# Projection groups that start before all input tiles are ready: matmul order, waits on the split operand, and placement of the norm steps

A Trainium2 kernel in raw Bass, reviewed for correctness before it was run.

## The reference

~~~python
import math
import jax, jax.numpy as jnp
from jax import lax
import numpy as np
D_MODEL = 1024
BATCH = 1
SEQ = 256
DEPTH = 1
MLA_HEADS = 8
MLA_Q_RANK = 384
MLA_KV_RANK = 256
MLA_NOPE = 64
MLA_ROPE = 32
MLA_V = 64
MLA_SCALE = 1.0 / math.sqrt(MLA_NOPE + MLA_ROPE)
ROPE_THETA = 10000.0
FOX_HEADS = 8
FOX_DIM = 64
FOX_SCALE = 1.0 / math.sqrt(FOX_DIM)
D_FF = 2816
CONV_WIDTH = 3
BLOCK_Q = 128
EPS = 1e-6
N_ADA = 6
IN_SPLITS = (
    MLA_Q_RANK,
    MLA_KV_RANK,
    MLA_ROPE,
    FOX_HEADS * FOX_DIM,
    FOX_HEADS * FOX_DIM,
    FOX_HEADS * FOX_DIM,
    FOX_HEADS,
    D_MODEL,
    D_MODEL,
)
D_IN = sum(IN_SPLITS)
IN_OFFSETS = tuple(int(v) for v in np.cumsum(IN_SPLITS)[:-1])
def rmsnorm(x, g):
    xf = x.astype(jnp.float32)
    y = xf * lax.rsqrt(jnp.mean(xf * xf, axis=-1, keepdims=True) + EPS)
    return (y * g.astype(jnp.float32)).astype(x.dtype)
def rope(x, positions):
    r = x.shape[-1]
    inv_freq = ROPE_THETA ** (-jnp.arange(0, r, 2, dtype=jnp.float32) / r)
    ang = positions.astype(jnp.float32)[..., None] * inv_freq
    cos = jnp.cos(ang)[:, :, None, :]
    sin = jnp.sin(ang)[:, :, None, :]
    xf = x.astype(jnp.float32)
    x1, x2 = xf[..., : r // 2], xf[..., r // 2:]
    out = jnp.concatenate([x1 * cos - x2 * sin, x2 * cos + x1 * sin], axis=-1)
    return out.astype(x.dtype)
def causal_block_attention(q, k, v, scale, log_cum=None):
    b, s, h, dk = q.shape
    nb = s // BLOCK_Q
    idx = jnp.arange(nb)
    qb = q.reshape(b, nb, BLOCK_Q, h, dk).transpose(1, 0, 2, 3, 4)
    key_pos = jnp.arange(s)
    if log_cum is not None:
        f_keys = log_cum.transpose(0, 2, 1)
        fb = log_cum.reshape(b, nb, BLOCK_Q, h).transpose(1, 0, 2, 3)
        xs = (idx, qb, fb)
    else:
        xs = (idx, qb)
    def one_block(args):
        i, qi = args[0], args[1]
        logits = jnp.einsum('bqhd,bkhd->bhqk', qi, k,
                            preferred_element_type=jnp.float32) * scale
        if log_cum is not None:
            fi = args[2].transpose(0, 2, 1)
            logits = logits + (fi[..., :, None] - f_keys[:, :, None, :])
        q_pos = i * BLOCK_Q + jnp.arange(BLOCK_Q)
        mask = key_pos[None, :] <= q_pos[:, None]
        logits = jnp.where(mask[None, None], logits, -jnp.inf)
        p = jax.nn.softmax(logits, axis=-1)
        return jnp.einsum('bhqk,bkhd->bqhd', p.astype(v.dtype), v)
    out = lax.map(one_block, xs)
    return out.transpose(1, 0, 2, 3, 4).reshape(b, s, h, v.shape[-1])
def hybrid_mixer(h, positions, w_in, q_norm_g, w_uq, kv_norm_g, w_ukv, b_forget,
                 w_o_mla, w_o_fox, w_out):
    b, s, _ = h.shape
    proj = h @ w_in
    cq, ckv, k_rope, fq, fk, fv, f_logit, g_mla, g_fox = jnp.split(proj, IN_OFFSETS, axis=-1)
    q = (rmsnorm(cq, q_norm_g) @ w_uq).reshape(b, s, MLA_HEADS, MLA_NOPE + MLA_ROPE)
    q_nope, q_rope = q[..., :MLA_NOPE], q[..., MLA_NOPE:]
    kv = (rmsnorm(ckv, kv_norm_g) @ w_ukv).reshape(b, s, MLA_HEADS, MLA_NOPE + MLA_V)
    k_nope, v_mla = kv[..., :MLA_NOPE], kv[..., MLA_NOPE:]
    q_rope = rope(q_rope, positions)
    k_rope = rope(k_rope[:, :, None, :], positions)
    q_mla = jnp.concatenate([q_nope, q_rope], axis=-1)
    k_mla = jnp.concatenate(
        [k_nope, jnp.broadcast_to(k_rope, (b, s, MLA_HEADS, MLA_ROPE))], axis=-1)
    o_mla = causal_block_attention(q_mla, k_mla, v_mla, MLA_SCALE).reshape(b, s, MLA_HEADS * MLA_V)
    log_f = jax.nn.log_sigmoid(f_logit.astype(jnp.float32) + b_forget.astype(jnp.float32))
    f_cum = jnp.cumsum(log_f, axis=1)
    o_fox = causal_block_attention(
        fq.reshape(b, s, FOX_HEADS, FOX_DIM), fk.reshape(b, s, FOX_HEADS, FOX_DIM),
        fv.reshape(b, s, FOX_HEADS, FOX_DIM), FOX_SCALE, f_cum).reshape(b, s, FOX_HEADS * FOX_DIM)
    y = jax.nn.sigmoid(g_mla) * (o_mla @ w_o_mla) + jax.nn.sigmoid(g_fox) * (o_fox @ w_o_fox)
    return y @ w_out
def conv_ffn(h, w_up, conv_w, conv_b, w_down):
    s = h.shape[1]
    u = h @ w_up
    up = jnp.pad(u, ((0, 0), (CONV_WIDTH - 1, 0), (0, 0)))
    u = conv_b + sum(conv_w[j] * up[:, j:j + s] for j in range(CONV_WIDTH))
    gate, val = u[..., :D_FF], u[..., D_FF:]
    return (jax.nn.silu(gate) * val) @ w_down
def modulate(hn, shift, scale):
    return hn * (1.0 + scale[:, None, :]) + shift[:, None, :]
def first_inputs(seed: int = 0) -> dict:
    key = jax.random.key(seed)
    ks = jax.random.split(key, 24)
    nrm = lambda k, shape, fan: jax.random.normal(k, shape, jnp.float32) * (fan ** -0.5)
    L = DEPTH
    x = jax.random.normal(ks[0], (BATCH, SEQ, D_MODEL), jnp.float32)
    c = jax.random.normal(ks[1], (BATCH, D_MODEL), jnp.float32)
    offsets = jax.random.randint(ks[2], (BATCH, 1), 0, 4096, dtype=jnp.int32)
    positions = offsets + jnp.arange(SEQ, dtype=jnp.int32)[None, :]
    return {
        "x": x,
        "c": c,
        "positions": positions,
        "w_ada": 0.5 * nrm(ks[3], (L, D_MODEL, N_ADA * D_MODEL), D_MODEL),
        "b_ada": 0.01 * jax.random.normal(ks[4], (L, N_ADA * D_MODEL), jnp.float32),
        "norm_mix_g": 1.0 + 0.1 * jax.random.normal(ks[5], (L, D_MODEL), jnp.float32),
        "w_in": nrm(ks[6], (L, D_MODEL, D_IN), D_MODEL),
        "q_norm_g": 1.0 + 0.1 * jax.random.normal(ks[7], (L, MLA_Q_RANK), jnp.float32),
        "w_uq": nrm(ks[8], (L, MLA_Q_RANK, MLA_HEADS * (MLA_NOPE + MLA_ROPE)), MLA_Q_RANK),
        "kv_norm_g": 1.0 + 0.1 * jax.random.normal(ks[9], (L, MLA_KV_RANK), jnp.float32),
        "w_ukv": nrm(ks[10], (L, MLA_KV_RANK, MLA_HEADS * (MLA_NOPE + MLA_V)), MLA_KV_RANK),
        "b_forget": jax.random.uniform(ks[11], (L, FOX_HEADS), jnp.float32, 1.0, 6.0),
        "w_o_mla": nrm(ks[12], (L, MLA_HEADS * MLA_V, D_MODEL), MLA_HEADS * MLA_V),
        "w_o_fox": nrm(ks[13], (L, FOX_HEADS * FOX_DIM, D_MODEL), FOX_HEADS * FOX_DIM),
        "w_out": nrm(ks[14], (L, D_MODEL, D_MODEL), D_MODEL),
        "norm_ffn_g": 1.0 + 0.1 * jax.random.normal(ks[15], (L, D_MODEL), jnp.float32),
        "w_up": nrm(ks[16], (L, D_MODEL, 2 * D_FF), D_MODEL),
        "conv_w": nrm(ks[17], (L, CONV_WIDTH, 2 * D_FF), CONV_WIDTH),
        "conv_b": 0.01 * jax.random.normal(ks[18], (L, 2 * D_FF), jnp.float32),
        "w_down": nrm(ks[19], (L, D_FF, D_MODEL), D_FF),
        "norm_final_g": 1.0 + 0.1 * jax.random.normal(ks[20], (D_MODEL,), jnp.float32),
    }
def first_block(x, c, positions, w_ada, b_ada, norm_mix_g, w_in, q_norm_g, w_uq, kv_norm_g,
              w_ukv, b_forget, w_o_mla, w_o_fox, w_out, norm_ffn_g, w_up, conv_w, conv_b,
              w_down, norm_final_g):
    c_act = jax.nn.silu(c)
    for l in range(DEPTH):
        ada = c_act @ w_ada[l] + b_ada[l]
        sh_m, sc_m, g_m, sh_f, sc_f, g_f = jnp.split(ada, N_ADA, axis=-1)
        h = modulate(rmsnorm(x, norm_mix_g[l]), sh_m, sc_m)
        mix = hybrid_mixer(h, positions, w_in[l], q_norm_g[l], w_uq[l], kv_norm_g[l], w_ukv[l],
                           b_forget[l], w_o_mla[l], w_o_fox[l], w_out[l])
        x = x + g_m[:, None, :] * mix
        h = modulate(rmsnorm(x, norm_ffn_g[l]), sh_f, sc_f)
        x = x + g_f[:, None, :] * conv_ffn(h, w_up[l], conv_w[l], conv_b[l], w_down[l])
    return rmsnorm(x, norm_final_g)
DEPTH_2 = 2
N_MIXERS = 2
DIFF_HEADS = 8
DIFF_HEAD_DIM = D_MODEL // DIFF_HEADS // 2
MOBA_HEADS = 16
MOBA_HEAD_DIM = D_MODEL // MOBA_HEADS
MOBA_BLOCK = 256
MOBA_TOPK = 3
D_FF_2 = 4 * D_MODEL
Q_BLOCK = 128
MOBA_Q_CHUNK = 32
RMS_EPS = 1e-6
NEG_INF = -1e30
N_DIFF_LAYERS = (DEPTH_2 + N_MIXERS - 1) // N_MIXERS
def alibi_slopes(n_heads):
    return np.array([2.0 ** (-8.0 * (h + 1) / n_heads) for h in range(n_heads)], dtype=np.float32)
def lambda_init_fn(layer_idx):
    return 0.8 - 0.6 * math.exp(-0.3 * layer_idx)
def rmsnorm_2(x, g):
    xf = x.astype(jnp.float32)
    y = xf * lax.rsqrt(jnp.mean(xf * xf, axis=-1, keepdims=True) + RMS_EPS) * g.astype(jnp.float32)
    return y.astype(x.dtype)
def squared_relu_mlp(h, w1, w2):
    return jnp.square(jax.nn.relu(h @ w1)) @ w2
def diff_attention(h, w_in, w_out, lam_params, subln_w, lam_init):
    B, T, _ = h.shape
    H, d = DIFF_HEADS, DIFF_HEAD_DIM
    q, k, v = jnp.split(h @ w_in, 3, axis=-1)
    q = q.reshape(B, T, H, 2, d).transpose(3, 0, 2, 1, 4)
    kf = k.reshape(B, T, H, 2, d).transpose(3, 0, 2, 1, 4).astype(jnp.float32)
    v = v.reshape(B, T, H, 2 * d).transpose(0, 2, 1, 3)
    lf = lam_params.astype(jnp.float32)
    lam = jnp.exp(jnp.sum(lf[0] * lf[1])) - jnp.exp(jnp.sum(lf[2] * lf[3])) + lam_init
    slopes = jnp.asarray(alibi_slopes(H))
    kpos = jnp.arange(T)
    scale = d ** -0.5
    def block(i):
        t0 = i * Q_BLOCK
        qb = lax.dynamic_slice_in_dim(q, t0, Q_BLOCK, axis=3).astype(jnp.float32)
        s = jnp.einsum('mbhqd,mbhkd->mbhqk', qb, kf) * scale
        dist = (t0 + jnp.arange(Q_BLOCK))[:, None] - kpos[None, :]
        bias = -slopes[:, None, None] * dist.astype(jnp.float32)
        s = jnp.where(dist >= 0, s + bias, NEG_INF)
        p = jax.nn.softmax(s, axis=-1)
        a = p[0] - lam * p[1]
        return jnp.einsum('bhqk,bhke->bhqe', a.astype(v.dtype), v)
    o = lax.map(block, jnp.arange(T // Q_BLOCK))
    o = o.transpose(1, 0, 3, 2, 4).reshape(B, T, H, 2 * d)
    o = rmsnorm_2(o, subln_w) * (1.0 - lam_init)
    return o.reshape(B, T, H * 2 * d) @ w_out
def moba_attention(h, w_in, w_out):
    B, T, _ = h.shape
    H, dh, BLK, QC = MOBA_HEADS, MOBA_HEAD_DIM, MOBA_BLOCK, MOBA_Q_CHUNK
    q, k, v = jnp.split(h @ w_in, 3, axis=-1)
    q = q.reshape(B, T, H, dh).transpose(0, 2, 1, 3)
    k = k.reshape(B, T, H, dh).transpose(0, 2, 1, 3)
    v = v.reshape(B, T, H, dh).transpose(0, 2, 1, 3)
    NB = -(-T // BLK)
    pad = NB * BLK - T
    kp = jnp.pad(k, ((0, 0), (0, 0), (0, pad), (0, 0)))
    vp = jnp.pad(v, ((0, 0), (0, 0), (0, pad), (0, 0)))
    kb = kp.reshape(B, H, NB, BLK, dh)
    vb = vp.reshape(B, H, NB, BLK, dh)
    kmean = jnp.mean(kb.astype(jnp.float32), axis=3)
    K_SEL = min(MOBA_TOPK, NB)
    slopes = jnp.asarray(alibi_slopes(H))
    scale = dh ** -0.5
    bi = jnp.arange(B)[:, None, None, None]
    hi = jnp.arange(H)[None, :, None, None]
    def chunk(c):
        t0 = c * QC
        j = t0 // BLK
        qc = lax.dynamic_slice_in_dim(q, t0, QC, axis=2).astype(jnp.float32)
        qpos = t0 + jnp.arange(QC)
        gate = jnp.einsum('bhqd,bhnd->bhqn', qc, kmean)
        gate = jnp.where(jnp.arange(NB) < j, gate, NEG_INF)
        _, idx = lax.top_k(gate, K_SEL)
        valid = jnp.arange(K_SEL) < j
        s0 = j * BLK
        k_own = lax.dynamic_slice_in_dim(kp, s0, BLK, axis=2).astype(jnp.float32)
        v_own = lax.dynamic_slice_in_dim(vp, s0, BLK, axis=2)
        d_own = (qpos[:, None] - (s0 + jnp.arange(BLK))[None, :]).astype(jnp.float32)
        sc_own = jnp.einsum('bhqd,bhkd->bhqk', qc, k_own) * scale - slopes[:, None, None] * d_own
        sc_own = jnp.where(d_own >= 0, sc_own, NEG_INF)
        k_sel = kb[bi, hi, idx]
        v_sel = vb[bi, hi, idx]
        sel_pos = idx[..., None] * BLK + jnp.arange(BLK)
        d_sel = (qpos[None, None, :, None, None] - sel_pos).astype(jnp.float32)
        sc_sel = (jnp.einsum('bhqd,bhqkld->bhqkl', qc, k_sel.astype(jnp.float32)) * scale
                  - slopes[None, :, None, None, None] * d_sel)
        sc_sel = jnp.where(valid[:, None], sc_sel, NEG_INF)
        sc = jnp.concatenate([sc_own, sc_sel.reshape(B, H, QC, K_SEL * BLK)], axis=-1)
        p = jax.nn.softmax(sc, axis=-1)
        p_own = p[..., :BLK].astype(v.dtype)
        p_sel = p[..., BLK:].reshape(B, H, QC, K_SEL, BLK).astype(v.dtype)
        return (jnp.einsum('bhqk,bhkd->bhqd', p_own, v_own)
                + jnp.einsum('bhqkl,bhqkld->bhqd', p_sel, v_sel))
    o = lax.map(chunk, jnp.arange(T // QC))
    o = o.transpose(1, 0, 3, 2, 4).reshape(B, T, H * dh)
    return o @ w_out
def second_inputs(seed: int = 0) -> dict:
    key = jax.random.key(seed)
    ks = jax.random.split(key, 10)
    f32 = jnp.float32
    x = jax.random.normal(ks[0], (BATCH, SEQ, D_MODEL), f32)
    attn_norm = 1.0 + 0.02 * jax.random.normal(ks[1], (DEPTH_2, D_MODEL), f32)
    w_in = jax.random.normal(ks[2], (DEPTH_2, D_MODEL, 3 * D_MODEL), f32) * D_MODEL ** -0.5
    w_out = jax.random.normal(ks[3], (DEPTH_2, D_MODEL, D_MODEL), f32) * D_MODEL ** -0.5
    diff_lambda = 0.1 * jax.random.normal(ks[4], (N_DIFF_LAYERS, 4, DIFF_HEAD_DIM), f32)
    diff_subln = 1.0 + 0.02 * jax.random.normal(ks[5], (N_DIFF_LAYERS, 2 * DIFF_HEAD_DIM), f32)
    mlp_norm = 1.0 + 0.02 * jax.random.normal(ks[6], (DEPTH_2, D_MODEL), f32)
    w_ff1 = jax.random.normal(ks[7], (DEPTH_2, D_MODEL, D_FF_2), f32) * D_MODEL ** -0.5
    w_ff2 = jax.random.normal(ks[8], (DEPTH_2, D_FF_2, D_MODEL), f32) * D_FF_2 ** -0.5
    final_norm = 1.0 + 0.02 * jax.random.normal(ks[9], (D_MODEL,), f32)
    return {"x": x, "attn_norm": attn_norm, "w_in": w_in, "w_out": w_out,
            "diff_lambda": diff_lambda, "diff_subln": diff_subln, "mlp_norm": mlp_norm,
            "w_ff1": w_ff1, "w_ff2": w_ff2, "final_norm": final_norm}
def second_block(x, attn_norm, w_in, w_out, diff_lambda, diff_subln, mlp_norm, w_ff1, w_ff2, final_norm):
    h = x
    for i in range(DEPTH_2):
        hn = rmsnorm_2(h, attn_norm[i])
        if i % N_MIXERS == 0:
            li = i // N_MIXERS
            m = diff_attention(hn, w_in[i], w_out[i], diff_lambda[li], diff_subln[li], lambda_init_fn(i))
        else:
            m = moba_attention(hn, w_in[i], w_out[i])
        h = h + m
        h = h + squared_relu_mlp(rmsnorm_2(h, mlp_norm[i]), w_ff1[i], w_ff2[i])
    return rmsnorm_2(h, final_norm)
def setup_inputs(seed=0):
    out = dict(first_inputs(seed))
    for name, value in second_inputs(seed + 1).items():
        if name != "x":
            out[name + "_2"] = value
    return out
def reference(
    x, c, positions, w_ada, b_ada, norm_mix_g, w_in, q_norm_g, w_uq, kv_norm_g, w_ukv, b_forget,
    w_o_mla, w_o_fox, w_out, norm_ffn_g, w_up, conv_w, conv_b, w_down, norm_final_g,
    attn_norm_2, w_in_2, w_out_2, diff_lambda_2, diff_subln_2, mlp_norm_2, w_ff1_2, w_ff2_2,
    final_norm_2,
):
    x = first_block(
        x, c, positions, w_ada, b_ada, norm_mix_g, w_in, q_norm_g, w_uq, kv_norm_g, w_ukv,
        b_forget, w_o_mla, w_o_fox, w_out, norm_ffn_g, w_up, conv_w, conv_b, w_down,
        norm_final_g,
    )
    return second_block(
        x, attn_norm_2, w_in_2, w_out_2, diff_lambda_2, diff_subln_2, mlp_norm_2, w_ff1_2,
        w_ff2_2, final_norm_2,
    )
_drawn_inputs = setup_inputs
def setup_inputs(seed=0):
    import zlib
    import numpy as np
    out = dict(_drawn_inputs(seed))
    spreads = {}
    factors = {'b_ada': 3.546,
     'norm_mix_g': 2.904,
     'q_norm_g': 8.0,
     'kv_norm_g': 3.516,
     'conv_b': 8.0,
     'diff_subln_2': 3.583,
     'mlp_norm_2': 2.708,
     'final_norm_2': 2.737}
    for name, (base, spread) in spreads.items():
        noise = np.random.default_rng([zlib.crc32(name.encode()), seed]).standard_normal(out[name].shape)
        drawn = base * np.exp(spread * noise) if base else spread * noise
        out[name] = __import__('jax').numpy.asarray(drawn.astype(out[name].dtype))
    for name, factor in factors.items():
        out[name] = (out[name] * factor).astype(out[name].dtype)
    return out
~~~

## The kernel before

This version passed the check below.

Parts that the change does not touch are left out, as marked.

~~~python
import math
from contextlib import ExitStack
import numpy as np
import concourse.bass as bass
from concourse import mybir
from concourse.alu_op_type import AluOpType as ALU
F32 = mybir.dt.float32
F32R = mybir.dt.float32r
I32 = mybir.dt.int32
ACT = mybir.ActivationFunctionType
T = 256
D = 1024
CH = 2048
EPS = 1e-6
NEG = -1e30
BIG = 3e38
MLA_SCALE = 1.0 / math.sqrt(96.0)
SCALE64 = 0.125
LAM_INIT = 0.8 - 0.6 * math.exp(0.0)
TWO_PI = 2.0 * math.pi
MAGIC = 12582912.0
C1 = 6.28125
C2 = float(np.float32(np.round((TWO_PI - C1) * 2.0**18) / 2.0**18))
C3 = float(np.float32(TWO_PI - C1 - C2))
RAW = 4
HL = 3
COLS = {}
# ... lines 28 to 38 left out
NCOL = _columns()
QKV_ORDER = (0, 4, 1, 5, 8, 2, 6, 9, 3, 7, 10, 11)
# ... lines 41 to 59 left out
USED = {"uq": 1536}
# ... lines 61 to 70 left out
class Program:
# ... lines 72 to 75 left out
    def op(self, engine, waits, issue, signal=None, by=1):
# ... lines 77 to 84 left out
        if signal not in self.sems:
            self.sems[signal] = self.ctx.enter_context(self.nc.semaphore(signal))
# ... lines 87 to 101 left out
def _build(nc, ctx, wall, wada, smalls, pos, xt, masks, lam4, alibi8, alibi16, out):
    def sb(name, shape, dt=F32):
        return ctx.enter_context(nc.sbuf_tensor(name, shape, dt))
    P = Program(nc, ctx)
# ... lines 106 to 109 left out
    X = sb("X", [128, 8, T])
# ... lines 111 to 114 left out
    QM = sb("QM", [128, 8, T])
    KM = sb("KM", [128, 8, T])
    with ExitStack() as first:
        QF, KF = (first.enter_context(nc.sbuf_tensor(name, [128, 8, T], F32)) for name in ("QF", "KF"))
    whi.append(sb("whi3", [128, CH], F32R))
    wlo.append(sb("wlo3", [128, CH], F32R))
    V = sb("V", [128, 2, 1024])
    GA = sb("GA", [128, 16, T])
    ACC = sb("ACC", [128, 1024])
    SQ = sb("SQ", [128, 4, T])
    COS = sb("COS", [128, T])
    SIN = sb("SIN", [128, T])
    PB = sb("PB", [128, 4, 384])
    PT = sb("PT", [128, 4, 384])
    TT = sb("TT", [128, 2, T])
    RB = sb("RB", [128, 2, T])
    ID = sb("ID", [128, 128])
    TRI = sb("TRI", [128, T])
    ONES = sb("ONES", [128, 128])
    SM = sb("SM", [128, NCOL])
    ADA = sb("ADA", [128, 48])
    GS = sb("GS", [128, 16])
    CA = sb("CA", [128, 8])
    GC = sb("GC", [128, 8])
    ST = sb("ST", [128, 10])
    RS = sb("RS", [128, 8])
    NM = sb("NM", [128, 8])
    LM = sb("LM", [128, 6])
    SW = sb("SW", [128, 1])
    LV = sb("LV", [128, 256])
    PS = ctx.enter_context(nc.psum_tensor("PS", [128, 8, 512], F32))
# ... lines 146 to 208 left out
    def ada_sum(cb, acc):
        b = gbank()
        for j in range(8):
            t = op("tensor", [acc, ones] + bank_free[b], lambda e, j=j, b=b: e.matmul(
                PS[:, b, j:j + 1], ACC[:, j * 128:(j + 1) * 128], ONES[:, 0:1],
                start=True, stop=True), "t_ada" if j == 7 else None)
        ada_free[:] = [t]
        tok = op("vector", [t, small], lambda e, b=b, cb=cb: e.tensor_tensor(
# ... lines 217 to 221 left out
    def steps(n):
        while n and ada0_steps:
            ada0_steps.pop(0)()
            n -= 1
    ada0_rows = ((1, 2), (2, 2), (2, 1), (2, 1))
    def ada0_products(p, half):
# ... lines 228 to 230 left out
        for k in range(ada0_rows[p][half]):
            c = CA[:, 4 * half + k:4 * half + k + 1]
            ada0_tok[("pe", j)] = op("tensor", [here, cact] + bank_free[row], lambda e, k=k, c=c: e.matmul(
                PS[0:1, row, :], c, src[:, k * 512:k * 512 + 512], start=half == 0 and k == 0, stop=False), "t_arow")
    def ada0_add(p, half):
        j = 2 * p + half
# ... lines 237 to 239 left out
        def step(k):
            w = src[:, k * 512:k * 512 + 512]
            c = CA[:, 4 * half + k:4 * half + k + 1]
            if half == 0 and k == n:
                free = [ada0_tok[("sum", p - 2)]] if p >= 2 else []
                t = op("vector", [here, cact] + free, lambda e: e.tensor_scalar(a, w, c, None, ALU.mult), "v_ada")
# ... lines 246 to 250 left out
    def ada0_sum(p):
        a = ACC[:, (p % 2) * 512:(p % 2) * 512 + 512]
        row = 4 + p % 2
        t = op("tensor", [ada0_tok[("v", p)], ones], lambda e: e.matmul(
            PS[0:1, row, :], ONES[:, 0:1], a, start=False, stop=True), "t_arow")
        ada0_tok[("sum", p)] = t
        r = op("scalar", [t], lambda e: e.activation(
# ... lines 258 to 260 left out
    def ada0_total(p):
        b = 6 + p % 2
        for q in range(4):
            m = op("tensor", [ada0_tok[("row", p)], mk] + bank_free[b], lambda e, q=q: e.transpose(
                PS[:, b, q:q + 1], PBf[0:1, (p % 2) * 512 + q * 128:(p % 2) * 512 + q * 128 + 128], ID[0:1, 0:1]),
                "t_ada" if q == 3 else None)
        two = lambda x, at: x[:, at + 2 * p:at + 2 * p + 2]
        op("vector", [m, small], lambda e: e.tensor_tensor(
            two(ADA, 0), PS[:, b, 0:2], two(SM, COLS["b_ada"]), ALU.add), None)
# ... lines 270 to 274 left out
    def take_weight(i, n, kind):
# ... lines 276 to 291 left out
        raw_free[i] = [lo_tok[n][1]]
    def weight_wait(n, last_col):
        half = (last_col - 1) // (CH // 2)
        return [hi_tok[n][half], lo_tok[n][half]]
    def take_next():
# ... lines 297 to 302 left out
        st["next"] = i + 1
        if i >= 2 and i + RAW < len(items):
            load(i + RAW)
    def ensure(n):
        while st["next"] < len(items) and max(hi_tok, default=-1) < n:
            take_next()
    bank_free = {b: [] for b in range(8)}
    rot = {"banks": [0, 1, 2, 3], "at": 0}
    def gbank():
        b = rot["banks"][rot["at"] % len(rot["banks"])]
        rot["at"] += 1
        return b
    def mm_begin(key):
# ... lines 316 to 321 left out
    def refill(n):
        if ada_late and ada_late[0][0] <= n:
            ada_late.pop(0)[1]()
        ensure(n + HL + (n + HL + 1 >= more_from))
        if chores:
            chores.pop(0)()
    def mm_T(n, kts, ncols, nt, dst, waits, xh, xl, xk, first=True, last=True, share=False, signal=None):
        slot = place(n)
        w0 = list(waits)
        tok = None
        for k in range(kts):
            wh = whi[slot][:, k * ncols + nt * 128:k * ncols + nt * 128 + 128]
            wl = wlo[slot][:, k * ncols + nt * 128:k * ncols + nt * 128 + 128]
            a, b = xh[:, xk(k), :], xl[:, xk(k), :]
            ww = (w0 if k == 0 else []) + weight_wait(n, k * ncols + nt * 128 + 128) + xwait(xk(k))
            def go(e, wh=wh, wl=wl, a=a, b=b, k=k):
                e.matmul(dst, wh, a, start=first and k == 0, stop=False, skip_group_check=share)
                e.matmul(dst, wh, b, start=False, stop=False, skip_group_check=share)
                return e.matmul(dst, wl, a, start=False, stop=last and k == kts - 1, skip_group_check=share)
            tok = op("tensor", ww, go, signal if k == kts - 1 else None)
        return tok
    def mm_N(n, kts, ncols, c0, nc_, dst, half, waits, xh, xl, xk, signal=None):
        slot = place(n)
        tok = None
        for k in range(kts):
            wh = whi[slot][:, k * ncols + c0:k * ncols + c0 + nc_]
            wl = wlo[slot][:, k * ncols + c0:k * ncols + c0 + nc_]
            a, b = (x[:, xk(k), half * 128:half * 128 + 128] for x in (xh, xl))
            ww = (list(waits) if k == 0 else []) + weight_wait(n, k * ncols + c0 + nc_) + xwait(xk(k))
            def go(e, wh=wh, wl=wl, a=a, b=b, k=k):
                e.matmul(dst, a, wh, start=k == 0, stop=False)
                e.matmul(dst, b, wh, start=False, stop=False)
                return e.matmul(dst, a, wl, start=False, stop=k == kts - 1)
            tok = op("tensor", ww, go, signal if k == kts - 1 else None)
        return tok
    xready = {}
    def xwait(k):
        return xready.get(k, [])
    heads = {"all": [], "scored": 0, "scaled": 0, "turned": 0, "valued": 0}
# ... lines 361 to 363 left out
    def middle():
        n, hs = dict(heads), heads["all"]
        if n["valued"] < n["turned"] and hs[n["valued"]][0]():
            hs[n["valued"]][1][3]()
            heads["valued"] += 1
        if post:
            post.pop(0)()
        if n["turned"] < n["scaled"] and n["turned"] - heads["valued"] < 2:
            hs[n["turned"]][1][2]()
            heads["turned"] += 1
        if n["scored"] < len(hs) and n["scored"] - heads["turned"] < 2:
            hs[n["scored"]][1][0]()
            heads["scored"] += 1
    def after():
        if post:
            post.pop(0)()
        if heads["scaled"] < heads["scored"]:
            heads["all"][heads["scaled"]][1][1]()
            heads["scaled"] += 1
    def advance():
        middle()
        after()
    def flush():
        while heads["valued"] < len(heads["all"]) or post:
            advance()
    def arriving(tiles):
        def hook(k):
            if k:
                advance()
            while k not in tiles:
                advance()
            xready[k] = tiles[k]
        return hook
    def chunk_T(key, x, evac, kts=8, ncols=256, pairs=1, xk=lambda k: k, mid=True, fill=True):
        xh, xl = x
        n = mm_begin(key)
        for pr in range(pairs):
            b = gbank()
            fr = list(bank_free[b])
            mm_T(n, kts, ncols, 2 * pr, PS[:, b, 0:T], fr, xh, xl, xk)
            if pr == 0 and mid:
                middle()
            tok = mm_T(n, kts, ncols, 2 * pr + 1, PS[:, b, T:2 * T], [], xh, xl, xk, signal="t_mm")
            if pr == pairs - 1:
                mm_end(n, tok)
            evac(pr, b, tok)
        after()
        if fill:
            refill(n)
    def together(keys, x, evacs, hook=None):
        xh, xl = x
        ns = [mm_begin(key) for key in keys]
        bs = [gbank() for _ in keys]
        order = [(0, 0), (0, 1), (1, 0), (1, 1)] + [(k, 2) for k in range(2) if len(keys) > 2]
        order += [(k, c) for k in range(2, 6) for c in range(len(keys))]
        order += [(k, c) for c in range(len(keys)) for k in (6, 7)]
        for k, c in order:
            if hook and c == 0:
                hook(k)
            n, b = ns[c], bs[c]
            slot = place(n)
            for nt in range(2):
                at = k * 256 + nt * 128
                wh, wl = whi[slot][:, at:at + 128], wlo[slot][:, at:at + 128]
                dst = PS[:, b, nt * T:nt * T + T]
                def go(e, wh=wh, wl=wl, dst=dst, k=k, nt=nt):
                    e.matmul(dst, wh, xh[:, k, :], start=k == 0 and nt == 0, stop=False, skip_group_check=True)
                    e.matmul(dst, wh, xl[:, k, :], start=False, stop=False, skip_group_check=True)
                    return e.matmul(dst, wl, xh[:, k, :], start=False, stop=k == 7, skip_group_check=True)
                tok = op("tensor", bank_free[b] + weight_wait(n, at + 128) + xwait(k), go,
                         "t_mm" if k == 7 and nt == 1 else None)
            if k == 7:
                mm_end(n, tok)
        three = len(ns) > 2
        for c, (b, evac) in enumerate(zip(bs, evacs)):
            evac(0, b, mm_tok[chunk_no[keys[c]]])
            if three and c == 0:
                refill(ns[0])
                refill(ns[1])
        after()
        if not three:
            for n in ns:
                refill(n)
    sq_free = {i: [] for i in range(4)}
    rb_free = {0: [], 1: []}
    def total(b, c0, parts):
        for i, (tile, waits) in enumerate(parts):
            for half in range(2):
                t = op("tensor", [ones] + list(waits) + bank_free[b], lambda e, i=i, tile=tile, half=half: e.matmul(
                    PS[:, b, c0 + half:c0 + half + 1], tile[:, half * 128:half * 128 + 128], ONES[:, 0:1],
                    start=i == 0 and half == 0, stop=i == len(parts) - 1, skip_group_check=True), "t_sq")
        return t
    def root(b, c0, n, tok, dim, dst, free=()):
        t = op("scalar", [tok, small] + list(free), lambda e: e.activation(
            dst, PS[:, b, c0:c0 + n], ACT.Sqrt, bias=col("eps"), scale=1.0 / dim), "a_sqrt")
        return op("vector", [t], lambda e: e.reciprocal(dst, dst), "v_rec")
    def spread(b, c0, src, n, tok):
        for h in range(n):
            t = op("tensor", [tok, mk], lambda e, h=h: e.matmul(
                PS[:, b, c0 + 128 * h:c0 + 128 * h + 128], src[:, h:h + 1].to_broadcast([128, 128]), ID[:, :],
                start=True, stop=True), "t_row" if h == n - 1 else None)
        return t
    def inverse_rms(b, tok, dim, cols, r):
        u = root(b, 0, 2, tok, dim, cols)
        def finish(copy=True):
            t = spread(b, 256, cols, 2, u)
            if not copy:
# ... lines 471 to 489 left out
    def square_pair(g):
# ... lines 491 to 494 left out
        if g in (1, 2):
            t = op("vector", [s], lambda e: e.tensor_tensor(fl(SQ, 2), fl(SQ, 2), fl(SQ, 0), ALU.add), "v_sq")
            sq_free[0] = sq_free[1] = nrm["acc"] = [t]
        elif g == 3:
            nrm["last"] = [s]
    def total_squares(b, c0):
# ... lines 501 to 547 left out
    ANG = PTf[:, 0:256]
# ... lines 549 to 551 left out
    def rotary(dst, cosine):
        KR, RR = (PTf[:, a + 512 * cosine:a + 512 * cosine + 256] for a in (256, 512))
# ... lines 554 to 566 left out
        return steps, lambda e: e.activation(dst[:, :], RR, ACT.Sin)
    both = [rotary(COS, True), rotary(SIN, False)]
    t = [ang, ang]
    while both[0][0]:
# ... lines 571 to 581 left out
    def warm(n):
        for _ in range(n):
            op("tensor", [ones], lambda e: e.matmul(PS[:, 0, 0:128], ONES[:, :], ONES[:, :], start=True, stop=True), None)
    warm(32)
    x_tok.update({k: xin for k in range(8)})
    for g in range(4):
        square_pair(g)
    ensure(0)
    rot["at"] = 1
    sb0 = gbank()
    t = total_squares(sb0, 0)
    rx = inverse_rms(sb0, t, D, ST[:, 0:2], 0)
    ada0_products(0, 0)
    ada0_add(0, 0)
    steps(4)
    ensure(1)
    rx = rx()
    def lam():
        for i in range(2):
            t = op("vector", [lam_in], lambda e, i=i: e.tensor_tensor_reduce(
                PTf[:, 1024 + i * 64:1088 + i * 64], LV[:, i * 128:64 + i * 128], LV[:, 64 + i * 128:128 + i * 128],
                1.0, 0.0, ALU.mult, ALU.add, LM[:, i:i + 1]), "v_lam")
        t = op("scalar", [t], lambda e: e.activation(LM[:, 2:4], LM[:, 0:2], ACT.Exp), "a_lam")
        t = op("vector", [t], lambda e: e.scalar_tensor_tensor(
            LM[:, 4:5], LM[:, 2:3], LAM_INIT, LM[:, 3:4], ALU.add, ALU.subtract), "v_lam")
        w = op("vector", [small], lambda e: e.tensor_scalar(SW[:, :], col("subln"), 1.0 - LAM_INIT, None, ALU.mult), "v_lam")
        return t, w
    H = (Hh, Hl)
    def next_tile(k):
        if k % 2 == 1:
            return
        p = k // 2
        def tiles(p):
            for i in (2 * p, 2 * p + 1):
                sl = i % 2
                t = op("scalar", [gs_tok[i], xn[i]] + tt_free.get(sl, []), lambda e, i=i, sl=sl: e.activation(
                    TT[:, sl, :], QM[:, i, :], ACT.Identity, scale=GS[:, i:i + 1], bias=ADA[:, i:i + 1]), "a_x")
                steps(1)
                h, lo = split(Hh[:, i, :], Hl[:, i, :], TT[:, sl, :], [t])
                tt_free[sl] = [lo]
                xready[i] = [h, lo]
        def follow(p):
            if p < 3:
                ada0_products(p + 1, 0)
                ada0_add(p + 1, 0)
                steps(4)
            ada0_total(p)
            if p < 3:
                ada0_add(p + 1, 1)
            tiles(p)
        if p == 0:
            ada0_products(0, 1)
            ada0_add(0, 1)
            steps(4)
# ... lines 636 to 663 left out
    FK = V[:, 0, 0:256]
# ... lines 665 to 723 left out
    VF, VM = V[:, :, 512:1024], V[:, :, 0:512]
    def chunk_N(key, x, evac):
# ... lines 726 to 728 left out
        middle()
        tok = mm_N(n, 8, 256, 0, 256, PS[:, b, 256:512], 1, [], x[0], x[1], lambda k: k, signal="t_mm")
        mm_end(n, tok)
        evac(b, tok)
# ... lines 733 to 782 left out
    def scores(heads):
        st_, vt_ = {}, {}
        for slot, q, k, waits, bias, scale in heads:
            b = 4 + slot % 2
            op("tensor", list(waits) + s_free.get(b, []), lambda e, b=b, q=q, k=k: e.matmul(
                PS[:, b, 0:128], q[:, 0:128], k[:, 0:128], start=True, stop=True), None)
            st_[slot] = op("tensor", [], lambda e, b=b, q=q, k=k: e.matmul(
                PS[:, b, 128:384], q[:, 128:256], k[:, 0:256], start=True, stop=True), "t_s")
        for slot, q, k, waits, bias, scale in heads:
            b = 4 + slot % 2
# ... lines 793 to 817 left out
    def turn(slot):
        b = 6 + slot % 2
        for j in range(3):
            t = op("tensor", [a_tok[slot], mk] + t_free.get(b, []), lambda e, j=j: e.transpose(
                PS[:, b, j * 128:j * 128 + 128], PB[:, slot, j * 128:j * 128 + 128], ID[:, :]),
                "t_t" if j == 2 else None)
# ... lines 824 to 828 left out
    def values(slot, v, dst, waits):
        op("tensor", [b_tok[slot]] + list(waits), lambda e: e.matmul(
            dst[:, 0:256], v(0), PT[:, slot, 0:256], start=True, stop=False), None)
        t = op("tensor", [], lambda e: e.matmul(
            dst[:, 128:256], v(1), PT[:, slot, 256:384], start=False, stop=True), "t_o")
        pt_free[slot] = [t]
        return t
    OB = 3
    otok = {}
    def pair_values(slots, v, tile, oh_free=()):
# ... lines 839 to 842 left out
        otok[tile] = [h, lo]
    def head_pair(i, qs, ks, vs, tile, bias, scale, waits, oh_free=lambda: [], ready=lambda: True):
        slots = [2 * (i % 2), 2 * (i % 2) + 1]
        new_head(
# ... lines 847 to 876 left out
    def ukv():
# ... lines 878 to 883 left out
        for half in range(2):
            b = gbank()
            tok = mm_N(n, 2, 1024, 512, 512, PS[:, b, :], half, list(bank_free[b]), Oh, Ol, lambda k: 3 + k, signal="t_mm")
            t = op("scalar", [tok, km_tok[0]], lambda e, b=b, half=half: e.activation(VM[:, half, :], PS[:, b, :], ACT.Copy), "a_ev")
            bank_free[b] = [t]
# ... lines 889 to 915 left out
    def step_o(i):
# ... lines 917 to 921 left out
        for part in (1, 0):
            if i == 0 and part == 0:
                flush()
                place3_free.append(("t_s", P.counts["t_s"]))
# ... lines 926 to 930 left out
            slot = place(n)
            for nt in range(2):
                if i == 0 and part == 1:
                    advance()
                for k in range(4):
                    kk = 4 * part + k
                    at = kk * 256 + nt * 128
                    wh, wl = whi[slot][:, at:at + 128], wlo[slot][:, at:at + 128]
                    dst = PS[:, b, nt * T:nt * T + T]
                    def go(e, wh=wh, wl=wl, kk=kk, dst=dst, k=k):
                        e.matmul(dst, wh, Oh[:, kk, :], start=k == 0, stop=False)
                        e.matmul(dst, wh, Ol[:, kk, :], start=False, stop=False)
                        return e.matmul(dst, wl, Oh[:, kk, :], start=False, stop=k == 3)
                    tok = op("tensor", bank_free[b] + weight_wait(n, at + 128) + xwait(kk), go,
                             "t_mm" if nt == 1 and k == 3 else None)
            toks.append(tok)
        mm_end(n, tok)
# ... lines 948 to 985 left out
    together([("out", i) for i in range(2)], H, [ev_out(i) for i in range(2)])
    chunk_T(("out", 2), H, ev_out(2), fill=False)
    n = mm_begin(("out", 3))
    gs_ffn = op("vector", [ada_acc[4], small], lambda e: e.scalar_tensor_tensor(
        GS[:, 8:16], ADA[:, 32:40], 1.0, col("norm_ffn_g", 0, 8), ALU.add, ALU.mult), "v_gs")
    def ffn_norm(pr, b, tok):
# ... lines 992 to 995 left out
        t = total_squares(sbank, 0)
        r = inverse_rms(sbank, t, D, ST[:, 0:2], 0)(False)
        apply(lambda k: X[:, k, :], range(8), lambda k: GS[:, 8 + k:9 + k], lambda k: ADA[:, 24 + k:25 + k], 0, r, H,
              waits=lambda k: [gs_ffn, ada_acc[3]], by=PS[:, sbank, 256:512])
# ... lines 1000 to 1005 left out
    UC = lambda s: PBf[:, s * 512:(s + 1) * 512]
    def up_one(j):
# ... lines 1008 to 1029 left out
        return ev, late
    def down(key, i, n_pairs, last_one=False):
        n = mm_begin(key)
        slot = place(n)
        done = {}
        for nt in range(8):
            b = 4 + nt // 2
            dst = PS[:, b, (nt % 2) * T:(nt % 2) * T + T]
            for k in range(2):
                tile = (2 * i + k) % 8
                wh, wl = (w[slot][:, k * 1024 + nt * 128:k * 1024 + nt * 128 + 128] for w in (whi, wlo))
                start = i == 0 and k == 0 and nt % 2 == 0
                stop = i == n_pairs - 1 and k == 1
                def go(e, dst=dst, wh=wh, wl=wl, tile=tile, start=start, stop=stop):
                    e.matmul(dst, wh, Oh[:, tile, :], start=start, stop=False, skip_group_check=True)
                    e.matmul(dst, wh, Ol[:, tile, :], start=False, stop=False, skip_group_check=True)
                    return e.matmul(dst, wl, Oh[:, tile, :], start=False, stop=stop, skip_group_check=True)
                last = nt == 7 and k == 1
                sig = "t_mm" if last or (i == n_pairs - 1 and nt % 2 == 1 and k == 1) else None
                fr = bank_free[b] + s_free.get(b, []) + t_free.get(b, []) if i == 0 else []
                tok = op("tensor", weight_wait(n, k * 1024 + nt * 128 + 128) + hid[2 * i + k] + fr, go, sig)
            if nt % 2 == 1:
                done[nt // 2] = tok
        mm_end(n, tok)
        for k in range(2):
# ... lines 1055 to 1059 left out
    def then(ev, last=None):
        def go(pr, b, tok):
            ev(pr, b, tok)
            while late:
                late.pop(0)()
            if last:
                last()
        return go
    for i in range(11):
        (e0, l0), (e1, l1) = up_one(2 * i), up_one(2 * i + 1)
# ... lines 1070 to 1081 left out
    x_free[:] = [mm_tok[chunk_no[("up", 21)]]]
    n, done = down(("down", 10), 10, 11, True)
    sq2 = PTf[:, 1024:1536]
    sum2 = PBf[:, 512:1024]
# ... lines 1086 to 1098 left out
            s2["acc"] = [t]
    def both_norms():
        b = OB
        total_squares(b, 0)
        t = total(b, 2, [(sum2[:, 0:T], s2["acc"]), (sum2[:, T:2 * T], [])])
        r1, r2 = ST[:, 4:6], ST[:, 0:2]
        u = root(b, 0, 2, t, D, r1)
        t = op("vector", [u], lambda e: e.scalar_tensor_tensor(r2, PS[:, b, 2:4], 1.0 / D, r1, ALU.mult, ALU.mult), "v_r")
        t = op("vector", [t], lambda e: e.tensor_tensor(r2, r2, r1, ALU.mult), "v_r")
        t = op("scalar", [t, small], lambda e: e.activation(r2, r2, ACT.Sqrt, bias=col("eps")), "a_sqrt")
        t = op("vector", [t], lambda e: e.reciprocal(r2, r2), "v_rec")
        t = op("vector", [t], lambda e: e.tensor_tensor(r2, r2, r1, ALU.mult), "v_r")
        def finish():
            spread(b, 256, r1, 2, t)
            u = spread(b, 0, r2, 2, t)
            nrm["r"] = op("scalar", [u] + rb_free[0] + rb_free[1], lambda e: e.activation(
                RB[:, :, :], PS[:, b, :].rearrange("p (j t) -> p j t", j=2), ACT.Copy), "a_rb")
            bank_free[b] = [nrm["r"]]
        nrm["finish"] = finish
    def residual(k):
        t = op("vector", [nrm["r"]], lambda e: e.scalar_tensor_tensor(
            X[:, k, :], X[:, k, :], col("norm_final_g", k), RB[:, 1, :], ALU.mult, ALU.mult), "v_x")
        x_tok[k] = t
    ga_free = [ga_done]
    qk_free, v_free = [], []
    gained = {}
    def one_norm():
        b = OB
        t = total_squares(b, 0)
        done = inverse_rms(b, t, D, ST[:, 0:2], 0)
        def finish():
            nrm["r"] = done()
        nrm["finish"] = finish
    def ev_qk(dst, toks, j):
        def ev(pr, b, tok):
            t = op("vector", [tok, nrm["r"]], lambda e: e.tensor_tensor(
                dst[:, 2 * j:2 * j + 2, :], PS[:, b, :].rearrange("p (j t) -> p j t", j=2),
                RB[:, 0, :].unsqueeze(1).to_broadcast([128, 2, T]), ALU.mult), "v_qk")
            bank_free[b] = rb_free[0] = [t]
            toks.append(t)
        return ev
    def ev_v(j, toks):
        def ev(b, tok):
            for half in range(2):
                t = op("scalar", [tok, nrm["r"]], lambda e, half=half: e.activation(
                    V[:, half, 256 * j:256 * j + 256], PS[:, b, half * 256:half * 256 + 256], ACT.Copy,
                    scale=ST[:, half:half + 1]), "a_ev")
            bank_free[b] = [t]
            toks.append(t)
        return ev
    for layer in range(2):
# ... lines 1150 to 1192 left out
        def subln(g):
# ... lines 1194 to 1199 left out
            def sums():
                for h in range(4):
                    t = op("tensor", [tk["sq"]] + t_free.get(b, []) + bank_free[b], lambda e, h=h: e.matmul(
                        PS[:, b, h:h + 1], fl(SQ, 0)[:, h * 128:h * 128 + 128], ONES[:, 0:1], start=True, stop=True),
                        "t_sq")
                sq_free[0] = sq_free[1] = [t]
                tk["r"] = root(b, 0, 4, t, 128, ST[:, 6:10])
            def rows():
                tk["m"] = spread(b, 0, ST[:, 6:10], 4, tk["r"])
            def finish():
                t = op("vector", [tk["m"], sw_tok] + tt_free.get(0, []) + tt_free.get(1, []), lambda e: e.scalar_tensor_tensor(
                    fl(TT, 0), fl(GA, 8 + 2 * g), SW[:, 0:1], PS[:, b, :], ALU.mult, ALU.mult), "v_nrm")
                bank_free[b] = [t]
                hh, lo = split(fl(Oh, 2 * g), fl(Ol, 2 * g), fl(TT, 0), [t], o_free)
                tt_free[0] = tt_free[1] = [lo]
                otok[2 * g] = otok[2 * g + 1] = [hh, lo]
            return [squares, sums, rows, finish]
        def moba_pair(i):
            h = 2 * i
            head_pair(
                i, [QM[64 * j:64 * j + 64, i, :] for j in range(2)], [KM[64 * j:64 * j + 64, i, :] for j in range(2)],
                lambda: [((lambda kb, j=j: V[:, kb, (h + j) * 64:(h + j + 1) * 64]), [vt[h // 4]]) for j in range(2)],
                i, lambda j: GA[:, h + j, :], SCALE64, lambda: [qt[i // 2], kt_[i // 2], al_tok],
                oh_free=lambda: o_free, ready=lambda: len(vt) > i // 2)
        def on_the_way(k):
            if k == 5:
                both_norms() if layer == 0 else one_norm()
                refill(chunk_no[(f"qkv{layer}", 0)] - 1)
            elif k == 7:
                nrm["finish"]()
        together([(f"qkv{layer}", 0), (f"qkv{layer}", 4)], H, [ev_qk(QM, qt, 0), ev_qk(KM, kt_, 0)], on_the_way)
        one_head = diff_head if layer == 0 else moba_pair
        for i, c in enumerate(QKV_ORDER[2:]):
            if i == 1:
                one_head(0)
                one_head(1)
            if layer == 0 and i in (6, 7, 8, 9):
                residual(2 * i - 12)
                residual(2 * i - 11)
            if c < 4:
                chunk_T((f"qkv{layer}", c), H, ev_qk(QM, qt, c))
            elif c < 8:
                chunk_T((f"qkv{layer}", c), H, ev_qk(KM, kt_, c - 4))
                one_head(2 * (c - 4))
                one_head(2 * (c - 4) + 1)
            else:
                chunk_N((f"qkv{layer}", c), H, ev_v(c - 8, vt))
        xready.clear()
        while 0 not in otok:
            advance()
        xready[0] = otok[0]
        h_used = mm_tok[chunk_no[(f"qkv{layer}", 11)]]
        x_free[:] = [h_used]
# ... lines 1253 to 1260 left out
        ga_free = [("v_s", P.counts["v_s"]), ("v_nrm", P.counts["v_nrm"])]
        rot.update(banks=[0, 1, 2, 3], at=3)
        chunk_T((f"out{layer}", 3), (Oh, Ol), ev_norm(3), fill=False)
        o_used = mm_tok[chunk_no[(f"out{layer}", 3)]]
        x_free[:] = []
# ... lines 1266 to 1275 left out
            def ev(pr, b, tok):
                t = op("vector", [tok, nrm["r"]] + wk_free.get(("r", s), []), lambda e: e.scalar_tensor_tensor(
                    r.rearrange("p (j t) -> p j t", j=2), PS[:, b, :].rearrange("p (j t) -> p j t", j=2), 0.0,
                    RB[:, 0, :].unsqueeze(1).to_broadcast([128, 2, T]), ALU.max, ALU.mult), "v_u")
                bank_free[b] = rb_free[0] = [t]
                st1["t"] = t
            def late():
                a = (2 * i) % 8
                fl = lambda x: x[:, a:a + 2, :].rearrange("p j t -> p (j t)")
                t = op("scalar", [st1["t"]] + wk_free.get(("m", s), []), lambda e: e.activation(m, r, ACT.Square), "a_u")
                wk_free[("r", s)] = [t]
                h, lo = split(fl(Oh), fl(Ol), m, [t], hid_free[a])
                wk_free[("m", s)] = [lo]
                hid[2 * i] = hid[2 * i + 1] = [h, lo]
            return ev, late
        def on_the_way(k):
            if k == 5:
                b = gbank()
                t = total_squares(b, 0)
                done = inverse_rms(b, t, D, ST[:, 2:4], 0)
                def finish():
                    nrm["r"] = done()
                nrm["finish"] = finish
                refill(chunk_no[(f"out{layer}", 3)])
            elif k == 7:
                nrm["finish"]()
        (e0, l0), (e1, l1) = mlp_one(0), mlp_one(1)
        late.append(l0)
        together([(f"ff1{layer}", 0), (f"ff1{layer}", 1)], H, [e0, then(e1)], on_the_way)
        late.append(l1)
        for i in range(2, 16):
            ev, lt = mlp_one(i)
            chunk_T((f"ff1{layer}", i), H, then(ev, lt if i == 15 else None))
            if i < 15:
                late.append(lt)
            if i >= 2:
                down((f"ff2{layer}", i - 2), i - 2, 16)
        down((f"ff2{layer}", 14), 14, 16)
        x_free[:] = [mm_tok[chunk_no[(f"ff1{layer}", 15)]]]
        n, done = down((f"ff2{layer}", 15), 15, 16, True)
        def gains(i):
            if layer == 0:
                gain_pair(i, lambda k: col("attn_norm", 8 + k))
                return
            for k in (2 * i, 2 * i + 1):
                gained[k] = op("scalar", [x_tok[k]], lambda e, k=k: e.activation(
                    QM[:, k, :], X[:, k, :], ACT.Copy, scale=col("final_norm", k)), "a_x")
        for i in range(4):
            ev_add(i)(0, 4 + i, done[i])
# ... lines 1325 to 1328 left out
            if i != 2:
                square_pair(i)
            if layer == 1 and i != 2:
                for g in range(max(i - 1, 0) if i == 3 else i, i + 1):
                    gains(g)
    b = gbank()
    t = total_squares(b, 0)
    r = inverse_rms(b, t, D, ST[:, 0:2], 0)(False)
    for k in range(0, 8, 2):
        t = op("vector", [r, gained[k + 1]], lambda e, k=k: e.tensor_tensor(
# ... lines 1339 to 1341 left out
    with nc.Block() as block:
# ... lines 1343 to 1353 left out
        def _(e):
            P.run("gpsimd", e)
        @block.tensor
        def _(e):
            P.run("tensor", e)
def _tiles(w, cols):
    k = w.shape[0] // 128
    return w[:, cols].reshape(k, 128, len(cols)).transpose(1, 0, 2).reshape(128, k * len(cols))
def _chunks(a):
# ... lines 1363 to 1366 left out
    cols_in = np.concatenate([cq, np.tile(ff, 8), kr, kr[sw], ckv, fk, fq, fv, gm, gf])
# ... lines 1368 to 1372 left out
    for kind, i in weight_order():
        c = r(256 * i, 256 * i + 256)
        if kind == "in":
            t = _tiles(a["w_in"][0], cols_in[c])
        elif kind == "uq":
            t = np.pad(_tiles(a["w_uq"][0], uq[512 * i:512 * i + 512]), ((0, 0), (0, 512)))
        elif kind == "ukv":
            t = _tiles(a["w_ukv"][0], ukv)
        elif kind == "o":
            t = np.concatenate([_tiles(a["w_o_mla"][0], c), _tiles(a["w_o_fox"][0], c)], axis=1)
        elif kind == "out":
            t = _tiles(a["w_out"][0], c)
        elif kind == "up":
            t = _tiles(a["w_up"][0], up[c])
        elif kind == "down":
            t = _tiles(a["w_down"][0][c], r(1024))
        else:
# ... lines 1390 to 1400 left out
def _smalls(a):
# ... lines 1402 to 1408 left out
    parts = [
# ... lines 1410 to 1412 left out
        np.tile(a["b_forget"][0], 16)[:, None], inv[p % 16][:, None].astype(np.float32),
# ... lines 1414 to 1417 left out
def _layout(a):
# ... lines 1419 to 1424 left out
    return {
# ... lines 1426 to 1428 left out
        "pos": np.tile(a["positions"], (128, 1)),
        "xt": a["x"][0].T.reshape(8, 128, 256).transpose(1, 0, 2),
        "masks": masks.astype(np.float32),
        "lam4": np.tile(a["diff_lambda_2"][0].reshape(1, 256), (128, 1)),
# ... lines 1433 to 1435 left out
def kernel(**inputs):
# ... lines 1437 to 1439 left out
    arrays = {k: np.ascontiguousarray(v) for k, v in _layout(a).items()}
    nc = _bacc.Bacc("TRN2", target_bir_lowering=False, num_devices=1)
    aps = [nc.dram_tensor(k, v.shape, mybir.dt.from_np(v.dtype), kind="ExternalInput").ap() for k, v in arrays.items()]
    o = nc.dram_tensor("out", (128, 8, 256), F32, kind="ExternalOutput").ap()
# ... lines 1444 to 1448 left out
~~~

## The change

In `together`, each k step is split in two. The products that need only the high part of the activation (`wh·xh`, `wl·xh`) issue once that part is written, and the product with the low part (`wh·xl`) follows behind its own wait, so TensorE need not sit idle while the residual is computed. A final hook call, `hook(8)`, runs after the last matmul. The row spread of the inverse RMS moves there, so it no longer interrupts the group's matmuls, and the sums of squares for the qkv groups move from step 5 to step 6. An unused pair of lists is also removed.

~~~diff
--- before.py
+++ after.py
@@ -387,8 +387,10 @@
         while heads["valued"] < len(heads["all"]) or post:
             advance()
     def arriving(tiles):
         def hook(k):
+            if k == 8:
+                return
             if k:
                 advance()
             while k not in tiles:
                 advance()
@@ -425,16 +427,19 @@
             for nt in range(2):
                 at = k * 256 + nt * 128
                 wh, wl = whi[slot][:, at:at + 128], wlo[slot][:, at:at + 128]
                 dst = PS[:, b, nt * T:nt * T + T]
-                def go(e, wh=wh, wl=wl, dst=dst, k=k, nt=nt):
+                def upper(e, wh=wh, wl=wl, dst=dst, k=k, nt=nt):
                     e.matmul(dst, wh, xh[:, k, :], start=k == 0 and nt == 0, stop=False, skip_group_check=True)
-                    e.matmul(dst, wh, xl[:, k, :], start=False, stop=False, skip_group_check=True)
-                    return e.matmul(dst, wl, xh[:, k, :], start=False, stop=k == 7, skip_group_check=True)
-                tok = op("tensor", bank_free[b] + weight_wait(n, at + 128) + xwait(k), go,
-                         "t_mm" if k == 7 and nt == 1 else None)
+                    return e.matmul(dst, wl, xh[:, k, :], start=False, stop=False, skip_group_check=True)
+                def lower(e, wh=wh, dst=dst, k=k):
+                    return e.matmul(dst, wh, xl[:, k, :], start=False, stop=k == 7, skip_group_check=True)
+                op("tensor", bank_free[b] + weight_wait(n, at + 128) + xwait(k)[0:1], upper)
+                tok = op("tensor", xwait(k)[1:], lower, "t_mm" if k == 7 and nt == 1 else None)
             if k == 7:
                 mm_end(n, tok)
+        if hook:
+            hook(8)
         three = len(ns) > 2
         for c, (b, evac) in enumerate(zip(bs, evacs)):
             evac(0, b, mm_tok[chunk_no[keys[c]]])
             if three and c == 0:
@@ -607,9 +612,9 @@
         w = op("vector", [small], lambda e: e.tensor_scalar(SW[:, :], col("subln"), 1.0 - LAM_INIT, None, ALU.mult), "v_lam")
         return t, w
     H = (Hh, Hl)
     def next_tile(k):
-        if k % 2 == 1:
+        if k % 2 == 1 or k == 8:
             return
         p = k // 2
         def tiles(p):
             for i in (2 * p, 2 * p + 1):
@@ -1119,9 +1124,8 @@
         t = op("vector", [nrm["r"]], lambda e: e.scalar_tensor_tensor(
             X[:, k, :], X[:, k, :], col("norm_final_g", k), RB[:, 1, :], ALU.mult, ALU.mult), "v_x")
         x_tok[k] = t
     ga_free = [ga_done]
-    qk_free, v_free = [], []
     gained = {}
     def one_norm():
         b = OB
         t = total_squares(b, 0)
@@ -1221,12 +1225,12 @@
                 lambda: [((lambda kb, j=j: V[:, kb, (h + j) * 64:(h + j + 1) * 64]), [vt[h // 4]]) for j in range(2)],
                 i, lambda j: GA[:, h + j, :], SCALE64, lambda: [qt[i // 2], kt_[i // 2], al_tok],
                 oh_free=lambda: o_free, ready=lambda: len(vt) > i // 2)
         def on_the_way(k):
-            if k == 5:
+            if k == 6:
                 both_norms() if layer == 0 else one_norm()
                 refill(chunk_no[(f"qkv{layer}", 0)] - 1)
-            elif k == 7:
+            elif k == 8:
                 nrm["finish"]()
         together([(f"qkv{layer}", 0), (f"qkv{layer}", 4)], H, [ev_qk(QM, qt, 0), ev_qk(KM, kt_, 0)], on_the_way)
         one_head = diff_head if layer == 0 else moba_pair
         for i, c in enumerate(QKV_ORDER[2:]):
@@ -1296,9 +1300,9 @@
                 def finish():
                     nrm["r"] = done()
                 nrm["finish"] = finish
                 refill(chunk_no[(f"out{layer}", 3)])
-            elif k == 7:
+            elif k == 8:
                 nrm["finish"]()
         (e0, l0), (e1, l1) = mlp_one(0), mlp_one(1)
         late.append(l0)
         together([(f"ff1{layer}", 0), (f"ff1{layer}", 1)], H, [e0, then(e1)], on_the_way)
~~~

## The check

The check is the build for the chip, then a run in the instruction-level simulator with its race detector on. The run must end, and the outputs must be finite and agree with the reference within bounds. The ways it can end:

A. it passes
B. a data race: two accesses to the same memory (SBUF, PSUM or DRAM) that nothing orders, a PSUM bank conflict among them
C. a semaphore race: a wait that different increments can meet, or an increment or clear that is not ordered with a wait and can change what the wait sees
D. deadlock or hang: instructions wait on each other for ever, whether the build finds the cycle, the simulator stops, or the run times out
E. NaN or inf turns up in an output or on the way
F. wrong values: finite, but they differ from the reference by more than the check allows
G. a read of memory that was never written or still holds another tile's data, or an access out of bounds
H. the build refuses the kernel: no space, an operand or instruction that the hardware rules do not allow, or a check of the builder such as low-precision accumulation
I. the chip stops the program with an error

## The review, before the run

**The weaker wait on the activation (highest risk).** `upper` reads `wh`, `wl` and `xh[:, k, :]` behind `bank_free[b] + weight_wait(n, at + 128) + xwait(k)[0:1]`. `lower` reads `wh` and `xl[:, k, :]` behind `xwait(k)[1:]`. This is right only if element 0 of each `xready` entry covers the write of the high tile.
- `next_tile` writes `xready[i] = [h, lo]`, and `arriving` copies `otok[...]`, which is `[h, lo]` or `[hh, lo]`.
- `split` returns the high token first. `tt_free[sl] = [lo]` shows that the second token belongs to the last reader of the source.
- A missing entry gives two empty slices, as before. A single-element list `[lo]` would also be safe, because `upper` would then wait for it.
- Only a list with an unrelated first token would break. The producers for `up`, `qkv` and `ff1` (`apply`, `gain_pair`) are left out, so this is the place that deserves the least trust.

**Weights.** `weight_wait` still returns both the hi and the lo token for the half, and it stands before `upper`, the only reader of `wl`. `lower` reuses `wh` later on the same in-order engine.

**PSUM accumulation.** Each chunk has one bank, and `nt` 0 and 1 use columns 0–255 and 256–511. The only start is the first `upper` at `k == 0 and nt == 0`. It clears the bits of the whole bank, so `nt == 1` overwrites on its first write and then adds. The page "PSUM — Partial Sum Buffer" describes exactly this use of a shared bank. `stop=k == 7` moved to `lower`, which is now the last matmul of the step. The three products are the same and only the sum order changes, so the numerics are safe.

**Signal counts.** `t_mm` is raised once per chunk, on `lower` at `k == 7 and nt == 1`, as before. `tok` is that op when `mm_end(n, tok)` runs. The release of weight slots and of H therefore covers the last read of `xl`.

**Hook calls.** For two keys the order ends (5,0), (5,1), (6,0), (7,0), (6,1), (7,1). The hook runs only at `c == 0`, so `hook(6)` fires once, before (6,0). `hook(8)` follows all the matmuls and precedes every `evac`.
- `arriving` returns at 8. Without that it would look for tile 8.
- `next_tile` returns at 8. Without that it would reach `p == 4`.
- Both `on_the_way` hooks call `nrm["finish"]()` at 8, and the evacuations read `nrm["r"]` only after it is set.

**Deadlock.** Between old hooks 5 and 7, and new hooks 6 and 8, no other op goes to ScalarE, VectorE or GpSimd. Their queues keep the same order, and only TensorE's order changes.
- The qkv `total_squares` now stands behind the k = 5 matmuls. Those need x tiles and weights whose ops were issued before the group.
- The spread now stands behind k = 6 and 7, with the same kind of dependency.
- The qkv `refill`, one step later, frees a slot used by an earlier chunk, whose matmuls are already in the TensorE stream. No cycle is visible.

**Banks of the norm.** For qkv the sums go to `OB` (bank 3). The sqrt reads them, VectorE follows it, and the spread waits on the VectorE token. For `ff1`, with `at=3` before `out` 3, that chunk takes bank 3, the group takes 0 and 1, and the norm takes 2. The group's matmuls stay in banks 0 and 1 and the next chunk takes its bank only after `finish`, so no chunk touches bank 2 before `finish`.

**RB and ST.** The writes keep their place in the ScalarE and VectorE queues. The RB copy in `both_norms` still waits for `rb_free`, and `residual` still comes after it.

**Removed names.** `qk_free, v_free` appear in no visible use. `ev_qk` and `ev_v` do not read them. A use in an omitted line would stop the build, but they look dead.

**Shapes and space.** No tile, slice or dtype changes. The extra op per step moves a TensorE wait and adds no new semaphore.

A 0.89, B 0.04, C 0.01, D 0.02, E 0.005, F 0.015, G 0.005, H 0.01, I 0.005
Forecast: A

## The result

The version passed the check.

## Which parts matter

Each of these was run through the same check:

- the change without its part at lines 611 to 611 (from `if k % 2 == 1:`) of the kernel before: passed the check

## Why

The version passed. The review's account of why is mostly readable in the printed code. Some of it rests on lines that are left out, which are named where they matter.

**The split wait.** Of the activation, `upper` reads only `xh`, behind `xwait(k)[0:1]`, and `lower` reads only `xl`, behind `xwait(k)[1:]`. The printed producers put the high token first: `xready[i] = [h, lo]`, `otok[tile] = [h, lo]`, and `[hh, lo]` in `subln`. `lower` drops `bank_free[b]` and the weight tokens, but it follows `upper` on the same in-order engine. A list whose first token does not follow the write of the high tile could have let `upper` read an unwritten or stale high tile (not run). The bodies of `split`, `apply` and `gain_pair` are left out, so that their first token covers the high tile is supported by the pass, not by a line.

**The end of each chunk.** `tok` comes from `lower`, with `"t_mm" if k == 7 and nt == 1`. The token given to `mm_end(n, tok)`, whose body is left out, and from there to `evac`, therefore covers the last matmul of the chunk. `h_used` comes from a later chunk, issued by `chunk_N` on the same in-order engine, and covers the group's last read of `xl` either way. With the signal left on `upper`, an evacuation could have read the bank before the last `lower` had added to it (not run).

**Accumulation.** The only start is the first matmul of `upper` at `k == 0 and nt == 0`. The skill page "PSUM — Partial Sum Buffer" says that such a matmul clears the written bits of the whole 2 KiB bank on the quadrants it writes. The first `nt == 1` write into columns 256 to 511 therefore overwrites, and everything after it adds. A second start at `nt == 1` would have cleared the bits of columns 0 to 255, and k = 1 would have overwritten the k = 0 sum (not run).

**The norm at step 8.** `hook(8)` is called after the matmul loop and before `evac(0, b, ...)`. `ev_qk` and the ff1 `ev` take `nrm["r"]` when they are traced, so they get the new token. Called after the evacuations, `nrm["finish"]()` would have left them with an old or missing token and an old `RB` (not run).

Inside the norm's bank, `spread` waits on the VectorE token `u` or `t`. That token follows the Sqrt, and in `both_norms` also the read of `PS[:, b, 2:4]`. No other printed TensorE op writes that bank between the sums and the spread, provided the qkv group does not itself hold bank 3 and `refill` runs no chore that writes it; the rotation set for the group and the contents of `chores` are not printed.

**Deadlock.** In the printed code every wait is a token returned by an `op` already traced, or a count read from `P.counts` at that point. Each engine is taken to run its ops in trace order; the body of `Program` is mostly left out. Moving the norm from k = 5 to k = 6, or the spread behind k = 7, keeps this true, because a token can be named in a wait only after its op has been traced.

**The guards.** Where `together` is given the hook of `arriving` (no such call is printed), that hook needs `if k == 8: return`: its loop `while k not in tiles` would otherwise look for a tile 8 that nothing printed makes (not run).

The guard in `next_tile` is not needed for the check, since the change without it passed. With the old test, k = 8 would give `p = 4`. A call of `follow(4)` would ask for `ada0_tok[("row", 4)]`, which no printed pass over p = 0 to 3 sets. So `follow(4)` is most likely never reached. Whether that is because of the lines left out after `steps(4)`, or because the hook never receives 8, is not settled.

No run shows the other parts undone, and no timing is shown.

## On a chip

No run on a chip is shown, so neither correctness on hardware nor any gain from the earlier start is settled. The single `t_mm` increment on the last `lower` rests on the skill page "TensorE: Matmul & The Clock Gate", which says that matmuls complete in program order. The new order of the sums was compared with the reference only in the simulator.

## The review in hindsight

The forecast was right. The deciding step was the trace of `xready` back to `[h, lo]` and `[hh, lo]`, together with the finding that `t_mm` sits on `lower` and that `hook(8)` comes before every `evac`. As far as the printed lines go, those three answer the race, the early evacuation and the stale `RB`.

One flaw is real. The review listed "`next_tile` returns at 8. Without that it would reach `p == 4`" beside the `arriving` guard, as if both were load-bearing. It did not follow p = 4 any further, and the version without that guard passed.

The deadlock paragraph ended at "No cycle is visible" after a case-by-case look. A shorter argument was available: printed waits name only tokens already traced, so moving an op later cannot create a cycle.

## What to carry to other kernels

When one wait is split into an early and a late part, find every producer of the token list and check that its first element covers what the early part reads. Put the completion signal on the last instruction that still reads the operand or writes the bank. For groups open at once in disjoint columns of one PSUM bank and on the same quadrants, keep the only start on the first matmul issued there. When a hook gets a new final call, check each hook for that argument and check that the call comes before whatever reads its result. A guard added along the way is not proof that the case it guards does harm.
